# A change to a kernel

A Trainium2 kernel in Tile for eight cores. Each change is traced through the code before it is run; then its result is given, and at the end why.

## The inputs

From the reference program:

~~~python
D_MODEL = 2048
BATCH = 1
SEQ = 256
DEPTH = 1
D_MIX = D_MODEL
ATTN_WIDTH = D_MIX // 2
HGRN_WIDTH = D_MIX - ATTN_WIDTH
ATTN_HEAD_DIM = 128
N_ATTN_HEADS = ATTN_WIDTH // ATTN_HEAD_DIM
HGRN_HEAD_DIM = 128
N_HGRN_HEADS = HGRN_WIDTH // HGRN_HEAD_DIM
IN_COLS = 3 * ATTN_WIDTH + 4 * HGRN_WIDTH
MOBA_BLOCK = 256
MOBA_TOPK = 3
MOBA_Q_BLOCK = 64
HGRN_CHUNK = 64
N_GROUPS = 4
EXPERTS_PER_GROUP = 4
N_EXPERTS = N_GROUPS * EXPERTS_PER_GROUP
TOPK_IN_GROUP = 2
D_EXPERT = D_MODEL // 2
RMS_EPS = 1e-6
kernel_name = "hymba_moba_hgrn2_hmoe_block"
_drawn_inputs = setup_float32
def setup_float32(seed: int = 0) -> dict:
    key = jax.random.key(0)
    ks = jax.random.split(key, 16)
    f32 = jnp.float32
    def nrm(k, shape, scale):
        return jax.random.normal(k, shape, f32) * scale
    return {
        "x": nrm(ks[0], (BATCH, SEQ, D_MODEL), 1.0),
        "norm_mix_g": 1.0 + nrm(ks[1], (DEPTH, D_MODEL), 0.02),
        "w_in": nrm(ks[2], (DEPTH, D_MODEL, IN_COLS), D_MODEL ** -0.5),
        "hgrn_lb_logits": nrm(ks[3], (DEPTH + 1, HGRN_WIDTH), 0.5),
        "hgrn_out_norm_g": 1.0 + nrm(ks[4], (DEPTH, HGRN_HEAD_DIM), 0.02),
        "w_out": nrm(ks[5], (DEPTH, D_MIX, D_MODEL), D_MIX ** -0.5),
        "norm_ffn_g": 1.0 + nrm(ks[6], (DEPTH, D_MODEL), 0.02),
        "w_group_router": nrm(ks[7], (DEPTH, D_MODEL, N_GROUPS), D_MODEL ** -0.5),
        "b_group_router": nrm(ks[8], (DEPTH, N_GROUPS), 0.01),
        "w_expert_router": nrm(ks[9], (DEPTH, N_GROUPS, D_MODEL, EXPERTS_PER_GROUP), D_MODEL ** -0.5),
        "b_expert_router": nrm(ks[10], (DEPTH, N_GROUPS, EXPERTS_PER_GROUP), 0.01),
        "w_gate": nrm(ks[11], (DEPTH, N_EXPERTS, D_MODEL, D_EXPERT), D_MODEL ** -0.5),
        "w_up": nrm(ks[12], (DEPTH, N_EXPERTS, D_MODEL, D_EXPERT), D_MODEL ** -0.5),
        "w_down": nrm(ks[13], (DEPTH, N_EXPERTS, D_EXPERT, D_MODEL), D_EXPERT ** -0.5),
        "final_norm_g": 1.0 + nrm(ks[14], (D_MODEL,), 0.02),
    }
def setup_float32(seed=0):
    import zlib
    import numpy as np
    out = dict(_drawn_inputs(seed))
    spreads = {}
    factors = {'hgrn_out_norm_g': 3.393,
     'b_group_router': 6.41,
     'b_expert_router': 21.365,
     'final_norm_g': 7.759,
     'norm_ffn_g': 4.038}
    for name, (base, spread) in spreads.items():
        noise = np.random.default_rng([zlib.crc32(name.encode()), seed]).standard_normal(out[name].shape)
        drawn = base * np.exp(spread * noise) if base else spread * noise
        out[name] = __import__('jax').numpy.asarray(drawn.astype(out[name].dtype))
    for name, factor in factors.items():
        out[name] = (out[name] * factor).astype(out[name].dtype)
    return out
def setup_inputs():
    return {k: jnp.asarray(v).astype(jnp.bfloat16) for k, v in setup_float32(0).items()}
~~~

## The kernel

This version passes the check below.

~~~python
import numpy as np
from concourse import mybir, bass
BF = mybir.dt.bfloat16
F16 = mybir.dt.float16
F32 = mybir.dt.float32
U8 = mybir.dt.uint8
I32 = mybir.dt.int32
ALU = mybir.AluOpType
ACTF = mybir.ActivationFunctionType
AX = mybir.AxisListType
N_CORES = 8
T = 256
D = 2048
H = 128
EPS = 1e-6
KT = D // 128
FE = 1024
FT = FE // 128
CAP = 64
INFLIGHT = 4
NEG = -1e30
GROUPS = [list(range(N_CORES))]
def input_shard_spec():
    A = ("core_a", "core_b", "hbm")
    return {
        "w_gate": (None, A, None, None),
        "w_up": (None, A, None, None),
        "w_down": (None, A, None, None),
        "w_out": (None, None, A),
        "hgrn_lb_logits": (None, A),
        "w_group_router": (None, A, None),
        "w_expert_router": (None, None, A, None),
    }
def kernel(tc, ins, outs):
    nc = tc.nc
    vec, act, pool, pe, sp = nc.vector, nc.scalar, nc.gpsimd, nc.tensor, nc.sync
    pid_sp = sp.partition_id()
    pid_v = vec.partition_id()
    pid_pe = pe.partition_id()
    core = np.zeros((N_CORES, 128, 2), np.float32)
    for r in range(N_CORES):
        core[r, :, 0] = 2.0 ** (-(r + 1))
        core[r, :, 1] = 1.0 if r == 0 else 0.0
    dco = nc.inline_tensor(core, name="cstco")
    x_d = ins["x"][0].rearrange("(p n) d -> p n d", n=2)
    win_d = ins["w_in"][0].rearrange("(k p) c -> p k c", p=128)
    out_d = outs[0][0].rearrange("(p n) d -> p n d", n=2)
    NX = T - CAP
    ET = mybir.EngineType
    with (
        tc.manual_schedule(engines={ET.PE, ET.Activation, ET.DVE, ET.Pool, ET.SP}),
        tc.sbuf_pool(name="keep", bufs=1) as keep,
        tc.sbuf_pool(name="wgu", bufs=1) as wgu,
        tc.psum_pool(name="ps", bufs=8) as psp,
    ):
        def bank(shape, dt=F32):
            return psp.tile(shape, dt, tag="bank", name="bank")
        cco = keep.tile([128, 2], F32, name="cco")
        on = keep.tile([128, 128], BF, name="on")
        idb = keep.tile([128, 128], BF, name="idb")
        id16 = keep.tile([128, 128], F16, name="id16")
        id32 = keep.tile([128, 128], F32, name="id32")
        on32 = keep.tile([128, 128], F32, name="on32")
        us = keep.tile([128, 128], BF, name="us")
        iota = keep.tile([128, T], F16, name="iota")
        rev = keep.tile([128, 4], F32, name="rev")
        epsb = keep.tile([128, 1], F32, name="epsb")
        rv = keep.tile([1, 2048 + 128 + 20], BF, name="rv")
        gb = keep.tile([128, D], BF, name="gb")
        def rsqrt(dst, src):
            act.activation(dst, src, ACTF.Ln, bias=epsb[:, 0:1])
            act.activation(dst, dst, ACTF.Exp, scale=-0.5)
        wmoe = {}
        chain = []
        todo = []
        def sync_after(i, j, why):
            tc.add_manual_dep(
                i.ins, j.ins.name,
                mybir.DependencyInfo(mybir.DependencyClass.Sync, mybir.DependencyReason.DATA),
                reason=why,
            )
        def issue(n, after=None):
            for _ in range(min(n, len(todo))):
                mk, src = todo.pop(0)
                i = sp.dma_start(out=mk(), in_=src)
                chain.append(i)
                if len(chain) > INFLIGHT:
                    sync_after(i, chain[-1 - INFLIGHT], "bound the loads in flight")
                if after is not None:
                    sync_after(i, after, "leave the DMA engines to this send")
                    after = None
        def load_gu(nm, e, pl):
            src = ins[nm][0, e].rearrange("(k p) f -> p k f", p=128)
            for fp in range(4):
                for kh in range(2):
                    def mk(key=(nm, e, fp, kh), tag=f"{nm}{e}{fp}{kh}"):
                        wmoe[key] = pl.tile([128, 8, 256], BF, name=tag, tag=tag)
                        return wmoe[key][:]
                    todo.append((mk, src[:, 8 * kh:8 * kh + 8, 256 * fp:256 * fp + 256]))
        wz = keep.tile([128, 512], BF, name="wz")
        def warm(n, w=512):
            pw = bank([128, 512])
            for _ in range(n):
                pe.matmul(pw[:, 0:w], lhsT=on[:], rhs=wz[:, 0:w], start=True, stop=True)
        x1all = keep.tile([128, 8, 2, 256], BF, name="x1all")
        x1mine = keep.tile([128, 2, 256], BF, name="x1mine")
        lgmine = keep.tile([128, 2, 21], F32, name="lgmine")
        lgall = keep.tile([128, 8, 2, 21], F32, name="lgall")
        bias20 = keep.tile([128, 20], F32, name="bias20")
        g2T = keep.tile([128, KT], F32, name="g2T")
        with tc.sbuf_pool(name="ph1", bufs=1) as ph:
            wc = ph.tile([128, KT, 384], BF, name="wc", tag="wc")
            hT = ph.tile([128, KT, T], F16, name="hT", tag="hT")
            NL = 8
            kqt = ph.tile([128, 2, NL, T], F16, name="kqt")
            junk = ph.tile([128, 2, D], BF, name="junk", tag="jx")
            sdist = ph.tile([128, 2, T], F32, name="sdist")
            psnd = ph.tile([128, 8, T], F16, name="psnd", tag="psnd")
            prcv = ph.tile([128, 8 * T], F16, name="prcv")
            xt = ph.tile([128, 2, D], BF, name="xt")
            wa = ph.tile([128, KT, 256], BF, name="wa", tag="wa")
            wb = ph.tile([128, KT, 256], BF, name="wb", tag="wb")
            rows = ph.tile([16, 128], BF, name="rows")
            pool.dma_start(out=rows[0:16, :], in_=ins["norm_mix_g"][0].rearrange("(k p) -> k p", p=128))
            for c in range(4):
                (sp, act)[c % 2].dma_start(out=xt[:, :, c * 512:c * 512 + 512], in_=x_d[:, :, c * 512:c * 512 + 512])
            rows2 = ph.tile([18, 128], BF, name="rows2")
            act.dma_start(out=rows2[0:16, :], in_=ins["norm_ffn_g"][0].rearrange("(k p) -> k p", p=128))
            act.dma_start(out=rows2[16:18, :], in_=ins["hgrn_lb_logits"][:, :])
            act.preload_act_table_set("natural_log_exp_and_others")
            pid_a = act.partition_id()
            cb = pid_sp * 896
            for h in range(2):
                sp.dma_start(out=wa[:, 8 * h:8 * h + 8, :], in_=win_d[:, 8 * h:8 * h + 8, bass.ds(cb, 256)])
            sp.dma_start(out=wb[:], in_=win_d[:, :, bass.ds(cb + 256, 256)])
            for h in range(2):
                sp.dma_start(out=wc[:, 8 * h:8 * h + 8, :], in_=win_d[:, 8 * h:8 * h + 8, bass.ds(cb + 512, 384)])
            wsl = [wa[:, :, 0:128], wa[:, :, 128:256], wb[:, :, 0:128], wb[:, :, 128:256]] + [wc[:, :, i * 128:i * 128 + 128] for i in range(3)]
            sp.dma_start(out=cco[:], in_=dco[bass.ds(pid_sp, 1), :, :].rearrange("a p c -> (a p) c"))
            sp.dma_start(out=rv[0:1, 0:D], in_=ins["final_norm_g"][:].unsqueeze(0))
            sp.dma_start(out=rv[0:1, D:D + 128], in_=ins["hgrn_out_norm_g"][:, :])
            sp.dma_start(out=rv[0:1, D + 128:D + 132], in_=ins["b_group_router"][:, :])
            sp.dma_start(out=rv[0:1, D + 132:D + 148], in_=ins["b_expert_router"][0].rearrange("g e -> (g e)").unsqueeze(0))
            load_gu("w_gate", 0, wgu)
            load_gu("w_up", 0, wgu)
            load_gu("w_gate", 1, wgu)
            issue(5)
            blkA = tc.collective(replica_groups=GROUPS, shared_outs=[prcv[:]], sems=1)
            cc = blkA.__enter__()
            pool.memset(on[:], 1.0)
            pool.affine_select(idb[:], on[:], [[-1, 128]], ALU.is_equal, 0.0, base=0, channel_multiplier=1)
            pool.memset(epsb[:], EPS)
            pool.memset(wz[:], 0.0)
            pool.memset(on32[:], 1.0)
            pool.affine_select(id32[:], on32[:], [[-1, 128]], ALU.is_equal, 0.0, base=0, channel_multiplier=1)
            pool.tensor_copy(id16[:], id32[:])
            pool.memset(psnd[:], 0.0)
            pool.affine_select(us[:], on[:], [[1, 128]], ALU.is_gt, 0.0, base=0, channel_multiplier=-1)
            for i in range(4):
                pool.memset(rev[:, i:i + 1], 4.0 - i)
            pool.iota(iota[:], [[1, T]], base=0, channel_multiplier=0, allow_small_or_imprecise_dtypes=True)
            kt_, qt_ = kqt[:, 0], kqt[:, 1]
            pool.memset(kqt[:], 0.0)
            a16 = [ph.tile([128, 128], F16, name=f"a16{i}") for i in range(3)]
            ti = ph.tile([128, 2, 128], I32, name="ti")
            pool.iota(ti[:, 0, :], [[1, 128]], base=0, channel_multiplier=0)
            pool.iota(ti[:, 1, :], [[0, 128]], base=0, channel_multiplier=1)
            pool.iota(sdist[:], [[-128, 2], [1, T]], base=0, channel_multiplier=-1, allow_small_or_imprecise_dtypes=True)
            gl = ph.tile([128, 36], F32, name="gl")
            def norm_rows(src, c0, nr):
                pr = bank([128, 18], BF)
                pe.transpose(pr[:, 0:nr], src[0:nr, :], idb[0:nr, 0:nr])
                vec.tensor_copy(gl[:, c0:c0 + nr], pr[:, 0:nr])
            norm_rows(rows, 0, 16)
            for k in range(KT):
                pt = bank([128, 2, 128], BF)
                for n in range(2):
                    pe.transpose(pt[:, n, :], xt[:, n, k * 128:(k + 1) * 128], idb[:])
                dst = hT[:, k, :].rearrange("d (j n) -> d n j", n=2)
                if k % 2:
                    act.activation(dst, pt[:], ACTF.Copy, scale=gl[:, k:k + 1])
                else:
                    vec.tensor_scalar(dst, pt[:], gl[:, k:k + 1], None, ALU.mult)
            ssq = ph.tile([128, 2], F32, name="ssq")
            rstd = ph.tile([128, 2], F32, name="rstd")
            act.activation(junk[:, 0, :], xt[:, 0, :], ACTF.Square, scale=D ** -0.5, accum_out=ssq[:, 0:1])
            vec.scalar_tensor_tensor(junk[:, 1, :], xt[:, 1, :], 1.0 / D, xt[:, 1, :], ALU.mult, ALU.mult, accum_out=ssq[:, 1:2])
            rsqrt(rstd[:], ssq[:])
            dg = ph.tile([128, 2, 128], F32, name="dg")
            for n in range(2):
                vec.tensor_scalar(dg[:, n, :], id32[:], rstd[:, n:n + 1], None, ALU.mult)
            rstdB = ph.tile([128, T], F32, name="rstdB")
            norm_rows(rows2, 16, 18)
            lbt = ph.tile([128, 4], F32, name="lbt")
            vec.tensor_scalar(lbt[:, 0:1], gl[:, 32:33], gl[:, 33:34], None, ALU.subtract)
            vec.tensor_scalar(lbt[:, 0:1], lbt[:, 0:1], -80.0, 80.0, ALU.max, ALU.min)
            act.activation(lbt[:, 1:2], lbt[:, 0:1], ACTF.Exp, scale=-1.0)
            vec.tensor_scalar(lbt[:, 2:3], lbt[:, 1:2], 1.0, None, ALU.add)
            vec.reciprocal(lbt[:, 2:3], lbt[:, 2:3])
            vec.tensor_tensor(lbt[:, 3:4], lbt[:, 1:2], lbt[:, 2:3], ALU.mult)
            vec.tensor_copy(g2T[:], gl[:, 16:32])
            vec.tensor_tensor(ti[:, 0, :], ti[:, 0, :], ti[:, 1, :], ALU.bitwise_xor)
            lvl = ph.tile([128, 8, 128], U8, name="lvl")
            for lv in range(2, 9):
                vec.tensor_scalar(lvl[:, lv - 1, :], ti[:, 0, :], 256 >> lv, None, ALU.is_lt)
            pps = [bank([128, T]) for _ in range(7)]
            def proj(j, k0, k1):
                for k in range(k0, k1):
                    pe.matmul(pps[j][:], lhsT=wsl[j][:, k, :], rhs=hT[:, k, :], start=(k == 0), stop=(k == KT - 1))
            proj(0, 0, 8)
            proj(1, 0, 8)
            proj(0, 8, 16)
            proj(1, 8, 16)
            prb = bank([128, 2, 128])
            for n in range(2):
                pe.matmul(prb[:, n, :], lhsT=on32[:], rhs=dg[:, n, :], start=True, stop=True)
            vec.tensor_copy(rstdB[:].rearrange("d (j n) -> d n j", n=2), prb[:])
            pool.tensor_scalar(sdist[:], sdist[:], cco[:, 0:1], None, ALU.mult)
            pool.affine_select(sdist[:], sdist[:], [[128, 2], [-1, T]], ALU.is_ge, NEG, base=0, channel_multiplier=1)
            gnb = ph.tile([128, 148], F32, name="gnb")
            for j in range(7):
                if j >= 2:
                    proj(j, 0, 16)
                slot = (pid_v * -1 + (j + 8)) & 7
                ev = vec.tensor_tensor(psnd[:, bass.ds(slot, 1), :].rearrange("p a t -> p (a t)"), pps[j][:], rstdB[:], ALU.mult)
                if j == 4:
                    pgb = bank([128, 148])
                    pe.matmul(pgb[:], lhsT=on[0:1, :], rhs=rv[0:1, D:D + 148], start=True, stop=True)
                    act.activation(gnb[:], pgb[:], ACTF.Copy)
                    pool.tensor_copy(bias20[:], gnb[:, 128:148])
            (s0,) = cc.sems
            i0 = cc.remote_dma_broadcast_einops(prcv[:].rearrange("p (r f) -> p r f", r=8), psnd[:], remote_sem=s0, rearrange="R p S f -> S p R f")
            cc.wait_inc(s0, i0, acquire=[prcv[:]])
            blkA.__exit__(None, None, None)
            oall = ph.tile([128, 2, 8, T], F16, name="oall", tag="wb")
            blkB = tc.collective(replica_groups=GROUPS, shared_outs=[oall[:], x1all[:], lgall[:]], sems=4)
            cc = blkB.__enter__()
            wo = ph.tile([128, 2, 8, 256], BF, name="wo", tag="wa")
            wr = ph.tile([128, 5, 2, 4], BF, name="wr")
            g2o = ph.tile([128, 2], BF, name="g2o")
            todo[:0] = [((lambda a=a: wo[:, a, :, :]), ins["w_out"][0, a * 1024:(a + 1) * 1024].rearrange("(r p) c -> p r c", p=128)) for a in range(2)]
            issue(1, ev)
            sp.dma_start(out=wr[:, 0, :, :], in_=ins["w_group_router"][0].rearrange("(p j) e -> p j e", j=2))
            sp.dma_start(out=wr[:, 1:5, :, :], in_=ins["w_expert_router"][0].rearrange("g (p j) e -> p g j e", j=2))
            sp.dma_start(out=g2o[:], in_=ins["norm_ffn_g"][0][bass.ds(pid_sp * 256, 256)].rearrange("(p j) -> p j", j=2))
            issue(8)
            def got(t, pid, a=0, w=T):
                slot = ((pid + (t + 1)) >> 3).with_bounds(min_val=0, max_val=1) + t
                return prcv[:, bass.ds(slot * T + a, w)]
            wrf = ph.tile([128, 2, 20], F32, name="wrf")
            g2of = ph.tile([128, 2], F32, name="g2of")
            def f32t(nm):
                return ph.tile([128, T], F32, name=nm)
            fl = ph.tile([128, 8, T], F32, name="fl", tag="jx")
            ef, eq, l1, l2, l3, r1, kk, qq = (fl[:, i, :] for i in range(8))
            bc = f32t("bc")
            r2 = ph.tile([128, T], F32, name="r2", tag="r2")
            fc = ph.tile([128, 2, T], F16, name="fc")
            jks = ph.tile([128, 256], BF, name="jks")
            vec.tensor_scalar(fc[:, 0, :], got(4, pid_v), -80.0, None, ALU.max)
            vec.tensor_scalar(fc[:, 1, :], got(3, pid_v), -80.0, None, ALU.max)
            act.activation(ef, fc[:, 0, :], ACTF.Exp, scale=-1.0)
            act.activation(l2, ef, ACTF.Ln, bias=1.0)
            act.activation(l1, ef, ACTF.Ln, scale=lbt[:, 2:3], bias=1.0)
            act.activation(eq, fc[:, 1, :], ACTF.Exp, scale=-1.0)
            act.activation(l3, eq, ACTF.Ln, bias=1.0)
            act.activation(r1, l2, ACTF.Exp, scale=-1.0)
            act.activation(r2[:], l3, ACTF.Exp, scale=-1.0)
            sc = ph.tile([128, 2, T], F32, name="sc")
            mx = ph.tile([128, 2], F32, name="mx")
            sm = ph.tile([128, 2], F32, name="sm")
            pr16 = ph.tile([128, 2, T], F16, name="pr16")
            for n in range(2):
                w = 128 * (n + 1)
                pss = bank([128, T])
                pe.matmul(pss[:, 0:w], lhsT=got(0, pid_pe, n * 128, 128), rhs=got(1, pid_pe, 0, w), start=True, stop=True)
                vec.scalar_tensor_tensor(sc[:, n, 0:w], pss[:, 0:w], H ** -0.5, sdist[:, n, 0:w], ALU.mult, ALU.add)
            ptv = bank([128, 6, 128], F16)
            for n in range(2):
                pe.transpose(ptv[:, n, :], got(2, pid_pe, n * 128, 128), id16[:])
                pe.transpose(ptv[:, 2 + n, :], got(5, pid_pe, n * 128, 128), id16[:])
                pe.transpose(ptv[:, 4 + n, :], got(6, pid_pe, n * 128, 128), id16[:])
            vec.tensor_tensor_scan(bc[:], l1, l2, 0.0, ALU.add, ALU.subtract)
            k16 = ph.tile([128, T], F16, name="k16")
            q16 = ph.tile([128, T], F16, name="q16")
            LV = (1, 2, 3, 4, 5, 6, 7, 0)
            dd = ph.tile([128, NL, T], F32, name="dd", tag="wc")
            ee = ph.tile([128, NL, T], F32, name="ee", tag="hT")
            def hv(a, lv):
                return a.rearrange("p (k h j) -> p k h j", h=2, j=(T >> lv) // 2)
            def decay(i):
                lv = LV[i]
                hb = (T >> lv) // 2
                bv = hv(bc[:], lv)
                mid = bv[:, :, 0, hb - 1:hb].broadcast_to([128, bv.shape[1], hb])
                dv = hv(dd[:, i, :], lv)
                vec.tensor_tensor(dv[:, :, 1, :], bv[:, :, 1, :], mid, ALU.subtract)
                (vec if i % 4 == 0 else pool).tensor_tensor(dv[:, :, 0, :], mid, bv[:, :, 0, :], ALU.subtract)
                if i % 2:
                    act.activation(ee[:, i - 1:i + 1, :], dd[:, i - 1:i + 1, :], ACTF.Exp)
            def scaled(i):
                lv = LV[i]
                vec.tensor_tensor(hv(qt_[:, i, :], lv)[:, :, 1, :], hv(ee[:, i, :], lv)[:, :, 1, :], hv(qq, lv)[:, :, 1, :], ALU.mult)
                (vec if i % 4 == 0 else pool).tensor_tensor(hv(kt_[:, i, :], lv)[:, :, 0, :], hv(ee[:, i, :], lv)[:, :, 0, :], hv(kk, lv)[:, :, 0, :], ALU.mult)
            vv = ph.tile([128, 4, 128], F16, name="vv")
            va16, v16 = vv[:, 0:2, :], vv[:, 2:4, :]
            decay(0)
            decay(1)
            vec.scalar_tensor_tensor(kk, ef, lbt[:, 3:4], r1, ALU.mult, ALU.mult)
            vec.tensor_tensor(qq, got(3, pid_v), r2[:], ALU.mult)
            decay(2)
            decay(3)
            for n in range(2):
                w = 128 * (n + 1)
                vec.tensor_reduce(mx[:, n:n + 1], sc[:, n, 0:w], AX.X, ALU.max, negate=True)
                act.activation(sc[:, n, 0:w], sc[:, n, 0:w], ACTF.Exp, bias=mx[:, n:n + 1], accum_out=sm[:, n:n + 1])
            decay(4)
            decay(5)
            for i in range(4):
                scaled(i)
            decay(6)
            decay(7)
            act.activation(vv[:], ptv[:, 0:4, :], ACTF.Copy)
            act.activation(k16[:], kk, ACTF.Copy)
            act.activation(q16[:], qq, ACTF.Copy)
            for i in range(4, 8):
                scaled(i)
            def score(s):
                pa = bank([128, 2, 128])
                for i in range(2):
                    sl = slice(i * 128, i * 128 + 128)
                    if s == 7:
                        pe.matmul(pa[:, i, :], lhsT=k16[:, sl], rhs=q16[:, sl], start=True, stop=True)
                    else:
                        pe.matmul(pa[:, i, :], lhsT=kt_[:, s, sl], rhs=qt_[:, s, sl], start=True, stop=True)
                for i in range(2):
                    if s == 0:
                        act.activation(a16[i][:], pa[:, i, :], ACTF.Copy)
                    else:
                        vec.copy_predicated(a16[i][:], lvl[:, s, :], pa[:, i, :])
            for s in range(3):
                score(s)
            vec.reciprocal(sm[:], sm[:])
            for n in range(2):
                w = 128 * (n + 1)
                vec.tensor_scalar(pr16[:, n, 0:w], sc[:, n, 0:w], sm[:, n:n + 1], None, ALU.mult)
            ppt = bank([128, 3, 128], F16)
            pe.transpose(ppt[:, 0, :], pr16[:, 0, 0:128], id16[:])
            pe.transpose(ppt[:, 1, :], pr16[:, 1, 0:128], id16[:])
            pe.transpose(ppt[:, 2, :], pr16[:, 1, 128:256], id16[:])
            pT = ph.tile([128, 3, 128], F16, name="pT")
            act.activation(pT[:], ppt[:], ACTF.Copy)
            for s in range(3, 5):
                score(s)
                warm(1, 256)
            poa = bank([128, 2, 128])
            pe.matmul(poa[:, 0, :], lhsT=va16[:, 0, :], rhs=pT[:, 0, :], start=True, stop=True)
            pe.matmul(poa[:, 1, :], lhsT=va16[:, 0, :], rhs=pT[:, 1, :], start=True, stop=False)
            pe.matmul(poa[:, 1, :], lhsT=va16[:, 1, :], rhs=pT[:, 2, :], start=False, stop=True)
            oa = ph.tile([128, T], F16, name="oa")
            act.activation(oa[:], poa[:].rearrange("p n t -> p (n t)"), ACTF.Copy)
            s0, s1, s2, s3 = cc.sems
            i0 = cc.remote_dma_broadcast_einops(oall[:, 0, :, :], oa[:], remote_sem=s0, repeat="R p f -> S p R f")
            gc = ph.tile([128, 2, H], F32, name="gc", tag="r2")
            eg = ph.tile([128, 2, H], F32, name="eg")
            sg = ph.tile([128, 2, H], F32, name="sg")
            vec.tensor_scalar(gc[:], ptv[:, 4:6, :], -80.0, None, ALU.max)
            act.activation(eg[:], gc[:], ACTF.Exp, scale=-1.0)
            act.activation(eg[:], eg[:], ACTF.Ln, bias=1.0)
            act.activation(eg[:], eg[:], ACTF.Exp, scale=-1.0)
            vec.tensor_tensor(sg[:], ptv[:, 4:6, :], gnb[:, 0:128].unsqueeze(1).broadcast_to([128, 2, H]), ALU.mult)
            for s in range(5, 8):
                score(s)
                warm(1, 256)
            pc = bank([128, 128])
            pe.matmul(pc[:], lhsT=kt_[:, 7, 0:128], rhs=qt_[:, 7, 128:256], start=True, stop=True)
            act.activation(a16[2][:], pc[:], ACTF.Copy)
            por = bank([128, 2, H])
            pe.matmul(por[:, 0, :], lhsT=a16[0][:], rhs=v16[:, 0, :], start=True, stop=True)
            pe.matmul(por[:, 1, :], lhsT=a16[2][:], rhs=v16[:, 0, :], start=True, stop=False)
            pe.matmul(por[:, 1, :], lhsT=a16[1][:], rhs=v16[:, 1, :], start=False, stop=True)
            warm(4)
            vec.tensor_tensor(sg[:], sg[:], eg[:], ALU.mult)
            pool.tensor_copy(g2of[:], g2o[:])
            for j in range(2):
                pool.tensor_scalar(wrf[:, j, :].rearrange("p (a e) -> p a e", e=4), wr[:, :, j, :], g2of[:, j:j + 1], None, ALU.mult)
            ors = ph.tile([128, 2], F32, name="ors")
            on16 = ph.tile([128, 2, H], F16, name="on16")
            for n in range(2):
                act.activation(jks[:, 0:H], por[:, n, :], ACTF.Square, scale=H ** -0.5, accum_out=ors[:, n:n + 1])
            rsqrt(ors[:], ors[:])
            for n in range(2):
                vec.scalar_tensor_tensor(on16[:, n, :], por[:, n, :], ors[:, n:n + 1], sg[:, n, :], ALU.mult, ALU.mult)
            pot = bank([128, 2, 128], F16)
            for n in range(2):
                pe.transpose(pot[:, n, :], on16[:, n, :], id16[:])
            orr = ph.tile([128, T], F16, name="orr")
            ev = vec.tensor_copy(orr[:], pot[:].rearrange("p n t -> p (n t)"))
            i1 = cc.remote_dma_broadcast_einops(oall[:, 1, :, :], orr[:], remote_sem=s1, repeat="R p f -> S p R f")
            issue(2, ev)
            cc.wait_inc(s0, i0, acquire=[oall[:, 0, :, :]])
            cc.wait_inc(s1, i1, acquire=[oall[:, 1, :, :]])
            x1fT = ph.tile([128, 2, 2, 256], F32, name="x1fT", tag="psnd")
            x1f = x1fT[:, 0]
            x1T = x1fT[:, 1].rearrange("p n (j c) -> p n j c", j=2)
            x1p = [bank([128, 256]), bank([128, 256])]
            for a in range(2):
                for n in range(2):
                    for r in range(8):
                        lhs = oall[:, a, r, :].rearrange("p (j n) -> p n j", n=2)[:, n, :]
                        pe.matmul(x1p[n][:], lhsT=lhs, rhs=wo[:, a, r, :], start=(a == 0 and r == 0), stop=(a == 1 and r == 7))
            plg = bank([128, 2, 20])
            ptt = []
            for n in range(2):
                vec.tensor_tensor(x1f[:, n, :], x1p[n][:], xt[:, n, bass.ds(pid_v * 256, 256)], ALU.add)
                ptt.append(bank([128, 2, 128]))
                for j in range(2):
                    pe.transpose(ptt[n][:, j, :], x1f[:, n, :].rearrange("p (c j) -> p j c", j=2)[:, j, :], id32[:])
                act.activation(x1mine[:, n, :], x1f[:, n, :], ACTF.Copy)
            i2 = cc.remote_dma_broadcast_einops(x1all[:], x1mine[:], remote_sem=s2, repeat="R p n f -> S p R n f")
            for n in range(2):
                vec.tensor_copy(x1T[:, n, :, :], ptt[n][:])
                act.activation(jks[:], x1f[:, n, :], ACTF.Square, scale=D ** -0.5, accum_out=lgmine[:, n, 20:21])
                for j in range(2):
                    pe.matmul(plg[:, n, :], lhsT=x1T[:, n, j, :], rhs=wrf[:, j, :], start=(j == 0), stop=(j == 1))
            ev = vec.tensor_copy(lgmine[:, :, 0:20], plg[:])
            i3 = cc.remote_dma_broadcast_einops(lgall[:], lgmine[:], remote_sem=s3, repeat="R p n f -> S p R n f")
            issue(4, ev)
            cc.wait_inc(s2, i2, acquire=[x1all[:]])
            cc.wait_inc(s3, i3, acquire=[lgall[:]])
            blkB.__exit__(None, None, None)
        with tc.sbuf_pool(name="moe", bufs=1, reuse_waits="tile") as mp:
            warm(12)
            load_gu("w_up", 1, mp)
            CH = ((0, 512), (512, 512), (1024, 512), (1536, 256), (1792, 256))
            nfree = 0
            for c, (c0, cw) in enumerate(CH):
                nh = cw // 256
                fs = FT // nh
                for e in range(2):
                    src = ins["w_down"][0, e].rearrange("(k p) d -> p k d", p=128)
                    for h in range(nh):
                        pl, tg = wgu, ("w_gate0" if nfree < 8 else "w_up0") + f"{nfree % 8 // 2}{nfree % 2}"
                        nfree += 1
                        def mk(e=e, c=c, h=h, pl=pl, tg=tg, fs=fs, cw=cw):
                            w = pl.tile([128, fs, cw], BF, name=f"wd{e}{c}{h}", tag=tg)
                            for f in range(fs):
                                wmoe["w_down", e, c, h * fs + f] = w[:, f, :]
                            return w[:]
                        todo.append((mk, src[:, h * fs:(h + 1) * fs, c0:c0 + cw]))
            issue(len(todo))
            def mt(nm, *sh):
                return mp.tile([128, *sh], F32, name=nm)
            lgs = mt("lgs", 2, 21)
            vec.tensor_reduce(lgs[:], lgall[:].rearrange("p r n f -> p n f r"), AX.X, ALU.add)
            rs = mt("rs", 2)
            rsqrt(rs[:], lgs[:, :, 20])
            lg = mt("lg", 2, 20)
            for n in range(2):
                vec.scalar_tensor_tensor(lg[:, n, :], lgs[:, n, 0:20], rs[:, n:n + 1], bias20[:], ALU.mult, ALU.add)
            lge = lg[:, :, 4:20].rearrange("p n (g e) -> p n g e", e=4)
            lgg = lg[:, :, 0:4]
            rev4 = rev[:].unsqueeze(1).unsqueeze(1).broadcast_to([128, 2, 4, 4])
            rev2 = rev[:].unsqueeze(1).broadcast_to([128, 2, 4])
            def b4(a):
                return a.unsqueeze(3).broadcast_to([128, 2, 4, 4])
            def b2(a):
                return a.unsqueeze(2).broadcast_to([128, 2, 4])
            m1, n1, m2, n2 = (mt(nm, 2, 4) for nm in ("m1", "n1", "m2", "n2"))
            s1_, s2_, el2, c2 = (mt(nm, 2, 4, 4) for nm in ("s1_", "s2_", "el2", "c2"))
            gm, gn_ = mt("gm", 2), mt("gn_", 2)
            gs, ge = mt("gs", 2, 4), mt("ge", 2, 4)
            TT = vec.tensor_tensor
            vec.tensor_reduce(m1[:], lge, AX.X, ALU.max)
            vec.tensor_reduce(gm[:], lgg, AX.X, ALU.max)
            TT(s1_[:], lge, b4(m1[:]), ALU.is_equal)
            TT(gs[:], lgg, b2(gm[:]), ALU.is_equal)
            TT(s1_[:], s1_[:], rev4, ALU.mult)
            TT(gs[:], gs[:], rev2, ALU.mult)
            vec.tensor_reduce(n1[:], s1_[:], AX.X, ALU.max)
            vec.tensor_reduce(gn_[:], gs[:], AX.X, ALU.max)
            TT(s1_[:], s1_[:], b4(n1[:]), ALU.is_equal)
            TT(gs[:], gs[:], b2(gn_[:]), ALU.is_equal)
            vec.scalar_tensor_tensor(el2[:], s1_[:], NEG, lge, ALU.mult, ALU.add)
            TT(ge[:], lgg, b2(gm[:]), ALU.subtract)
            vec.tensor_reduce(m2[:], el2[:], AX.X, ALU.max)
            TT(s2_[:], el2[:], b4(m2[:]), ALU.is_equal)
            e2 = mt("e2", 2, 4)
            TT(e2[:], m2[:], m1[:], ALU.subtract)
            TT(s2_[:], s2_[:], rev4, ALU.mult)
            act.activation(ge[:], ge[:], ACTF.Exp)
            act.activation(e2[:], e2[:], ACTF.Exp)
            vec.tensor_reduce(n2[:], s2_[:], AX.X, ALU.max)
            TT(s2_[:], s2_[:], b4(n2[:]), ALU.is_equal)
            TT(c2[:], s1_[:], s2_[:], ALU.add)
            def own(a):
                return a[:].rearrange("p n g e -> p n (g e)")[:, :, bass.ds(pid_v * 2, 2)]
            def ownb(a):
                return a[:, :, bass.ds((pid_v >> 1).with_bounds(min_val=0, max_val=3), 1)].broadcast_to([128, 2, 2])
            selb = mp.tile([128, 6], BF, name="selb")
            vec.memset(selb[:, 0:2], 0.0)
            TT(selb[:, 2:6].rearrange("p (n e) -> p n e", e=2), own(c2), ownb(gs), ALU.mult)
            ppos = bank([128, 4])
            pe.matmul(ppos[:], lhsT=us[:], rhs=selb[:, 2:6], start=True, stop=False)
            pe.matmul(ppos[:], lhsT=on[:], rhs=selb[:, 0:4], start=False, stop=True)
            pcnt = bank([128, 2])
            pe.matmul(pcnt[:], lhsT=on[:], rhs=selb[:, 2:4], start=True, stop=False)
            pe.matmul(pcnt[:], lhsT=on[:], rhs=selb[:, 4:6], start=False, stop=True)
            posm = mt("posm", 4)
            vec.tensor_scalar(posm[:], selb[:, 2:6], -1000.0, 1000.0, ALU.mult, ALU.add)
            TT(posm[:], posm[:], ppos[:], ALU.add)
            oh = mp.tile([128, 4, CAP], F16, name="oh")
            pgm = mp.tile([128, 2, 128], F16, name="pgm")
            pcm = mp.tile([128, 2, 128], F16, name="pcm")
            TT(oh[:], iota[:, 0:CAP].unsqueeze(1).broadcast_to([128, 4, CAP]), posm[:].unsqueeze(2).broadcast_to([128, 4, CAP]), ALU.is_equal)
            for n in range(2):
                vec.tensor_scalar(pgm[:, n, :], oh[:, 2 * n:2 * n + 2, :].rearrange("p a s -> p (a s)"), rs[:, n:n + 1], None, ALU.mult)
            hg = mp.tile([128, KT, 128], F16, name="hg", tag="hg")
            for k4 in range(KT // 4):
                pgt = bank([128, 4, 128])
                for kk_ in range(4):
                    k = k4 * 4 + kk_
                    r, hf = k // 2, k % 2
                    for n in range(2):
                        pe.matmul(pgt[:, kk_, :], lhsT=x1all[:, r, n, hf * 128:hf * 128 + 128], rhs=pgm[:, n, :], start=(n == 0), stop=(n == 1))
                for kk_ in range(4):
                    k = k4 * 4 + kk_
                    if k % 2:
                        act.activation(hg[:, k, :], pgt[:, kk_, :], ACTF.Copy, scale=g2T[:, k:k + 1])
                    else:
                        vec.tensor_scalar(hg[:, k, :], pgt[:, kk_, :], g2T[:, k:k + 1], None, ALU.mult)
            gw = mt("gw", 2)
            vec.tensor_reduce(gw[:], ge[:], AX.X, ALU.add)
            w1, w2 = mt("w1", 2, 4), mt("w2", 2, 4)
            vec.scalar_tensor_tensor(w1[:], e2[:], 1.0, b2(gw[:]), ALU.add, ALU.mult)
            vec.reciprocal(w1[:], w1[:])
            TT(w2[:], e2[:], w1[:], ALU.mult)
            ocmb, oc2 = mt("ocmb", 2, 2), mt("oc2", 2, 2)
            TT(ocmb[:], own(s1_), ownb(w1), ALU.mult)
            TT(oc2[:], own(s2_), ownb(w2), ALU.mult)
            TT(ocmb[:], ocmb[:], oc2[:], ALU.add)
            TT(ocmb[:], ocmb[:], ownb(gs), ALU.mult)
            for n in range(2):
                TT(pcm[:, n, :].rearrange("p (e s) -> p e s", e=2), oh[:, 2 * n:2 * n + 2, :], ocmb[:, n, :].unsqueeze(2).broadcast_to([128, 2, CAP]), ALU.mult)
            base = mp.tile([128, 2, D], BF, name="base", tag="base")
            for n in range(2):
                act.activation(base[:, n, :].rearrange("p (r c) -> p r c", r=8), x1all[:, :, n, :], ACTF.Copy, scale=cco[:, 1:2])
            cnti = mp.tile([128, 3], I32, name="cnti")
            vec.tensor_copy(cnti[:, 0:2], pcnt[:])
            vec.tensor_tensor(cnti[:, 2:3], cnti[:, 0:1], cnti[:, 1:2], ALU.max)
            hid = mp.tile([128, 2, FT, CAP], BF, name="hid")
            for e in range(2):
                gu = []
                for nm in ("w_gate", "w_up"):
                    pgu = bank([128, FT, CAP])
                    for f in range(FT):
                        for k in range(KT):
                            pe.matmul(pgu[:, f, :], lhsT=wmoe[nm, e, f // 2, k // 8][:, k % 8, f % 2 * 128:f % 2 * 128 + 128], rhs=hg[:, k, e * CAP:(e + 1) * CAP],
                                      start=(k == 0), stop=(k == KT - 1))
                    gu.append(pgu)
                    if e == 0 and nm == "w_gate":
                        pct = bank([128, 2, 128], F16)
                        for n in range(2):
                            pe.transpose(pct[:, n, :], pcm[:, n, :], id16[:])
                        cT = mp.tile([128, 2, 128], F16, name="cT")
                        vec.tensor_copy(cT[:], pct[:])
                    if nm == "w_gate":
                        sl_ = mp.tile([128, FT, CAP], F32, name="silu", tag="silu")
                        vec.tensor_scalar(sl_[:], pgu[:], -80.0, None, ALU.max)
                        act.activation(sl_[:], sl_[:], ACTF.Exp, scale=-1.0)
                        act.activation(sl_[:], sl_[:], ACTF.Ln, bias=1.0)
                        act.activation(sl_[:], sl_[:], ACTF.Exp, scale=-1.0)
                        vec.tensor_tensor(sl_[:], pgu[:], sl_[:], ALU.mult)
                if e == 0:
                    for i in range(4):
                        pgb = bank([128, 512])
                        pe.matmul(pgb[:], lhsT=on[0:1, :], rhs=rv[0:1, i * 512:(i + 1) * 512], start=True, stop=True)
                        act.activation(gb[:, i * 512:(i + 1) * 512], pgb[:], ACTF.Copy)
                vec.tensor_tensor(hid[:, e], sl_[:], gu[1][:], ALU.mult)
            def overflow(op):
                for e in range(2):
                    pgx = op.tile([128, 2, NX], F16, name="pgx", tag="pgx")
                    pcx = op.tile([128, 2, NX], F16, name="pcx", tag="pcx")
                    for n in range(2):
                        i = 2 * n + e
                        vec.tensor_scalar(pgx[:, n, :], iota[:, CAP:T], posm[:, i:i + 1], rs[:, n:n + 1], ALU.is_equal, ALU.mult)
                        vec.tensor_scalar(pcx[:, n, :], iota[:, CAP:T], posm[:, i:i + 1], ocmb[:, n, e:e + 1], ALU.is_equal, ALU.mult)
                    hgx = op.tile([128, KT, NX], F16, name="hgx", tag="hgx")
                    for k in range(KT):
                        pgt = bank([128, NX])
                        for n in range(2):
                            pe.matmul(pgt[:], lhsT=x1all[:, k // 2, n, k % 2 * 128:k % 2 * 128 + 128], rhs=pgx[:, n, :], start=(n == 0), stop=(n == 1))
                        vec.tensor_scalar(hgx[:, k, :], pgt[:], g2T[:, k:k + 1], None, ALU.mult)
                    pcT = op.tile([128, 2, 2, 128], F16, name="pcT", tag="pcT")
                    pa = bank([128, 2, 128], F16)
                    pb = bank([64, 2, 128], F16)
                    for n in range(2):
                        pe.transpose(pa[:, n, :], pcx[:, n, 0:128], id16[:])
                        pe.transpose(pb[:, n, :], pcx[:, n, 128:NX], id16[:])
                    vec.tensor_copy(pcT[:, 0], pa[:])
                    vec.tensor_copy(pcT[0:64, 1], pb[:])
                    hidx = op.tile([128, FT, NX], BF, name="hidx", tag="hidx")
                    for f in range(FT):
                        ps = []
                        for nm in ("w_gate", "w_up"):
                            w = op.tile([128, KT, 128], BF, name="wx", tag="x" + nm)
                            pool.dma_start(out=w[:], in_=ins[nm][0, e].rearrange("(k p) f -> p k f", p=128)[:, :, f * 128:f * 128 + 128])
                            p = bank([128, NX])
                            for k in range(KT):
                                pe.matmul(p[:], lhsT=w[:, k, :], rhs=hgx[:, k, :], start=(k == 0), stop=(k == KT - 1))
                            ps.append(p)
                        t = op.tile([128, NX], F32, name="tx", tag="tx")
                        vec.tensor_scalar(t[:], ps[0][:], -80.0, None, ALU.max)
                        act.activation(t[:], t[:], ACTF.Exp, scale=-1.0)
                        act.activation(t[:], t[:], ACTF.Ln, bias=1.0)
                        act.activation(t[:], t[:], ACTF.Exp, scale=-1.0)
                        vec.tensor_tensor(t[:], ps[0][:], t[:], ALU.mult)
                        vec.tensor_tensor(hidx[:, f, :], ps[1][:], t[:], ALU.mult)
                    for c in range(8):
                        cs = slice(c * 256, c * 256 + 256)
                        w = op.tile([128, FT, 256], BF, name="wx", tag="xw_down")
                        pool.dma_start(out=w[:], in_=ins["w_down"][0, e].rearrange("(k p) d -> p k d", p=128)[:, :, cs])
                        yx = op.tile([128, 2, 256], BF, name="yx", tag="yx")
                        for h, m in ((0, 128), (1, 64)):
                            py = bank([m, 256])
                            for f in range(FT):
                                pe.matmul(py[:], lhsT=hidx[:, f, h * 128:h * 128 + m], rhs=w[:, f, :], start=(f == 0), stop=(f == FT - 1))
                            vec.tensor_copy(yx[0:m, h, :], py[:])
                        for n in range(2):
                            po = bank([128, 256])
                            pe.matmul(po[:], lhsT=pcT[:, 0, n, :], rhs=yx[:, 0, :], start=True, stop=False)
                            pe.matmul(po[:], lhsT=pcT[0:64, 1, n, :], rhs=yx[0:64, 1, :], start=False, stop=True)
                            vec.tensor_tensor(base[:, n, cs], base[:, n, cs], po[:], ALU.add)
            cnt = nc.values_load(cnti[0:1, 2:3], min_val=0, max_val=T, skip_runtime_bounds_check_because="a count of the 256 tokens")
            with tc.If(cnt > CAP):
                with tc.sbuf_pool(name="ovf", bufs=1) as op:
                    overflow(op)
            tp_ = tc.sbuf_pool(name="tail", bufs=1, reuse_waits="tile")
            tp = tp_.__enter__()
            def tt(nm, *sh):
                return tp.tile([128, *sh], F32, name=nm)
            NCH = len(CH)
            selm = tp.tile([128, 16], BF, name="selm")
            selw = tt("selw", 16)
            vec.tensor_reduce(selw[:], idb[:].rearrange("p (r a) -> p a r", a=16), AX.X, ALU.add)
            vec.tensor_copy(selm[:], selw[:])
            snd = [tp.tile([128, 2, cw], BF, name=f"snd{c}") for c, (c0, cw) in enumerate(CH)]
            rcv = [tp.tile([128, 2, cw], BF, name=f"rcv{c}") for c, (c0, cw) in enumerate(CH)]
            own_ = [tp.tile([16, 2, cw], BF, name=f"own{c}", tag=f"own{c % 2}") for c, (c0, cw) in enumerate(CH)]
            fin = [tp.tile([128, 2, cw], BF, name=f"fin{c}") for c, (c0, cw) in enumerate(CH)]
            ssf = tt("ssf", 2, NCH)
            jk = tp.tile([128, 512], F32, name="jk")
            jl = tp.tile([128, 512], BF, name="jl")
            cc2 = tc.collective(replica_groups=GROUPS, shared_outs=[t[:] for t in rcv + fin], sems=2 * NCH)
            cc = cc2.__enter__()
            sa, sg_ = cc.sems[:NCH], cc.sems[NCH:]
            prs = {}
            def reduce_mm(c):
                c0, cw = CH[c]
                prs[c] = [bank([16, cw]), bank([16, cw])]
                for n in range(2):
                    pe.matmul(prs[c][n][:], lhsT=selm[:], rhs=rcv[c][:, n, :], start=True, stop=True)
            def reduce_send(c):
                vec.tensor_copy(own_[c][:, 0, :], prs[c][0][:])
                act.activation(own_[c][:, 1, :], prs[c][1][:], ACTF.Copy)
                i0 = cc.remote_dma_broadcast_einops(fin[c][:], own_[c][:], remote_sem=sg_[c], repeat="R a n f -> S (R a) n f")
                cc.wait_inc(sg_[c], i0, acquire=[fin[c][:]])
            def sumsq_chunk(c):
                c0, cw = CH[c]
                act.activation(jk[:, 0:cw], fin[c][:, 0, :], ACTF.Square, scale=D ** -0.5, accum_out=ssf[:, 0, c:c + 1])
                vec.scalar_tensor_tensor(jl[:, 0:cw], fin[c][:, 1, :], 1.0 / D, fin[c][:, 1, :], ALU.mult, ALU.mult, accum_out=ssf[:, 1, c:c + 1])
                vec.tensor_tensor(fin[c][:], fin[c][:], gb[:, c0:c0 + cw].unsqueeze(1).broadcast_to([128, 2, cw]), ALU.mult)
            pys = {}
            def down(c, e):
                c0, cw = CH[c]
                if e == 0:
                    pys[c] = bank([128, cw])
                for f in range(FT):
                    pe.matmul(pys[c][e * 64:(e + 1) * 64, :], lhsT=hid[:, e, f, :], rhs=wmoe["w_down", e, c, f],
                              start=(f == 0), stop=(f == FT - 1))
            yvs = {}
            def evac(c):
                c0, cw = CH[c]
                yvs[c] = tp.tile([128, cw], BF, name="yv", tag=f"yv{c % 2}")
                hw = cw // 2
                act.activation(yvs[c][:, 0:hw], pys[c][:, 0:hw], ACTF.Copy)
                vec.tensor_copy(yvs[c][:, hw:cw], pys[c][:, hw:cw])
            def send(c):
                c0, cw = CH[c]
                for n in range(2):
                    po = bank([128, cw])
                    pe.matmul(po[:], lhsT=idb[:], rhs=base[:, n, c0:c0 + cw], start=True, stop=False)
                    pe.matmul(po[:], lhsT=cT[:, n, :], rhs=yvs[c][:], start=False, stop=True)
                    if n:
                        act.activation(snd[c][:, n, :], po[:], ACTF.Copy)
                    else:
                        vec.tensor_copy(snd[c][:, n, :], po[:])
                i0 = cc.remote_dma_broadcast_einops(rcv[c][:], snd[c][:], remote_sem=sa[c], rearrange="R (S a) n f -> S (R a) n f")
                cc.wait_inc(sa[c], i0, acquire=[rcv[c][:]])
            for c in range(5):
                down(c, 0)
                down(c, 1)
                evac(c)
                if c >= 2:
                    reduce_mm(c - 2)
                send(c)
                if c >= 2:
                    reduce_send(c - 2)
                if c == 4:
                    sumsq_chunk(0)
            reduce_mm(3)
            reduce_send(3)
            sumsq_chunk(1)
            reduce_mm(4)
            reduce_send(4)
            sumsq_chunk(2)
            sumsq_chunk(3)
            sumsq_chunk(4)
            cc2.__exit__(None, None, None)
            tot = tt("tot", 2)
            vec.tensor_reduce(tot[:], ssf[:], AX.X, ALU.add)
            rsqrt(tot[:], tot[:])
            res = mp.tile([128, 2, D], BF, name="res", tag="base")
            for n in range(2):
                for c, (c0, cw) in enumerate(CH):
                    if c < 2 + n:
                        vec.tensor_scalar(res[:, n, c0:c0 + cw], fin[c][:, n, :], tot[:, n:n + 1], None, ALU.mult)
                    else:
                        act.activation(res[:, n, c0:c0 + cw], fin[c][:, n, :], ACTF.Copy, scale=tot[:, n:n + 1])
                    if c in (1, 4):
                        h = c // 4 * 1024
                        sp.dma_start(out=out_d[:, n, h:h + 1024], in_=res[:, n, h:h + 1024])
            tp_.__exit__(None, None, None)
~~~

## The check

Each version is built for the chip and then run in the instruction-level simulator with its race detector on. The run must end, and the outputs must be finite and agree with the reference within bounds. A version can fail by a data race, a semaphore race, a deadlock, NaN or inf, wrong values, a read of memory that it has not written, or a refusal by the build. The simulator fills memory that was never written with NaN and refuses most reads of bytes that still belong to an earlier tile. Tile gives a tile its slot at its first write; tiles of one tag take their slots in the order in which the code first writes them, while other ready work may be reordered; a deadlock over slots is found when the kernel is built. The race detector takes semaphore waits and drains, with what follows from them, as order. Queue order serves between TensorE's matmuls and transposes, except in the row-tile case below; on another engine it does not order a compute instruction's write after an earlier compute instruction's read, whatever the distance. It also counts as data races, when nothing orders them, two engines on one PSUM bank and 32-partition quadrant, reads included; two matmuls from different row tiles of one tiling mode into one bank and quadrant; and two Pool instructions in which different Q7 cores both read or both write the same 16 partitions, the cores being counted from each operand's start partition. A wait on an engine's compute instruction covers its earlier compute instructions. Most reads of SBUF or PSUM bytes last written under another tensor's name are refused, padding included.

## Change 1, to the kernel above

~~~diff
--- before.py
+++ after.py
@@ -4,6 +4,7 @@
 F16 = mybir.dt.float16
 F32 = mybir.dt.float32
 U8 = mybir.dt.uint8
+U16 = mybir.dt.uint16
 I32 = mybir.dt.int32
 ALU = mybir.AluOpType
 ACTF = mybir.ActivationFunctionType
@@ -646,11 +647,10 @@
             vec.tensor_copy(selm[:], selw[:])
             snd = [tp.tile([128, 2, cw], BF, name=f"snd{c}") for c, (c0, cw) in enumerate(CH)]
             rcv = [tp.tile([128, 2, cw], BF, name=f"rcv{c}") for c, (c0, cw) in enumerate(CH)]
-            own_ = [tp.tile([16, 2, cw], BF, name=f"own{c}", tag=f"own{c % 2}") for c, (c0, cw) in enumerate(CH)]
-            fin = [tp.tile([128, 2, cw], BF, name=f"fin{c}") for c, (c0, cw) in enumerate(CH)]
-            ssf = tt("ssf", 2, NCH)
-            jk = tp.tile([128, 512], F32, name="jk")
-            jl = tp.tile([128, 512], BF, name="jl")
+            own_ = [tp.tile([16, 2, cw + 2], U16, name=f"own{c}", tag=f"own{c % 2}") for c, (c0, cw) in enumerate(CH)]
+            fin = [tp.tile([128, 2, cw + 2], U16, name=f"fin{c}") for c, (c0, cw) in enumerate(CH)]
+            ssf = tt("ssf", 2)
+            jk = tp.tile([16, 512], BF, name="jk")
             cc2 = tc.collective(replica_groups=GROUPS, shared_outs=[t[:] for t in rcv + fin], sems=2 * NCH)
             cc = cc2.__enter__()
             sa, sg_ = cc.sems[:NCH], cc.sems[NCH:]
@@ -661,15 +661,19 @@
                 for n in range(2):
                     pe.matmul(prs[c][n][:], lhsT=selm[:], rhs=rcv[c][:, n, :], start=True, stop=True)
             def reduce_send(c):
-                vec.tensor_copy(own_[c][:, 0, :], prs[c][0][:])
-                act.activation(own_[c][:, 1, :], prs[c][1][:], ACTF.Copy)
+                c0, cw = CH[c]
+                for n in range(2):
+                    vec.tensor_tensor(own_[c][:, n, 0:cw].bitcast(BF), prs[c][n][:], gb[0:16, c0:c0 + cw], ALU.mult)
+                    act.activation(jk[:, 0:cw], prs[c][n][:], ACTF.Square, scale=D ** -0.5, accum_out=own_[c][:, n, cw:cw + 2].bitcast(F32))
                 i0 = cc.remote_dma_broadcast_einops(fin[c][:], own_[c][:], remote_sem=sg_[c], repeat="R a n f -> S (R a) n f")
                 cc.wait_inc(sg_[c], i0, acquire=[fin[c][:]])
-            def sumsq_chunk(c):
-                c0, cw = CH[c]
-                act.activation(jk[:, 0:cw], fin[c][:, 0, :], ACTF.Square, scale=D ** -0.5, accum_out=ssf[:, 0, c:c + 1])
-                vec.scalar_tensor_tensor(jl[:, 0:cw], fin[c][:, 1, :], 1.0 / D, fin[c][:, 1, :], ALU.mult, ALU.mult, accum_out=ssf[:, 1, c:c + 1])
-                vec.tensor_tensor(fin[c][:], fin[c][:], gb[:, c0:c0 + cw].unsqueeze(1).broadcast_to([128, 2, cw]), ALU.mult)
+            def sumsq(c):
+                cw = CH[c][1]
+                part = fin[c][:, :, cw:cw + 2].bitcast(F32).rearrange("p n a -> p (n a)")
+                if c == 0:
+                    vec.tensor_copy(ssf[:], part)
+                else:
+                    vec.tensor_tensor(ssf[:], ssf[:], part, ALU.add)
             pys = {}
             def down(c, e):
                 c0, cw = CH[c]
@@ -706,28 +710,23 @@
                 send(c)
                 if c >= 2:
                     reduce_send(c - 2)
-                if c == 4:
-                    sumsq_chunk(0)
             reduce_mm(3)
             reduce_send(3)
-            sumsq_chunk(1)
             reduce_mm(4)
             reduce_send(4)
-            sumsq_chunk(2)
-            sumsq_chunk(3)
-            sumsq_chunk(4)
+            for c in range(5):
+                sumsq(c)
             cc2.__exit__(None, None, None)
             tot = tt("tot", 2)
-            vec.tensor_reduce(tot[:], ssf[:], AX.X, ALU.add)
-            rsqrt(tot[:], tot[:])
+            rsqrt(tot[:], ssf[:])
             res = mp.tile([128, 2, D], BF, name="res", tag="base")
             for n in range(2):
                 for c, (c0, cw) in enumerate(CH):
-                    if c < 2 + n:
-                        vec.tensor_scalar(res[:, n, c0:c0 + cw], fin[c][:, n, :], tot[:, n:n + 1], None, ALU.mult)
+                    if c < 3:
+                        vec.tensor_scalar(res[:, n, c0:c0 + cw], fin[c][:, n, 0:cw].bitcast(BF), tot[:, n:n + 1], None, ALU.mult)
                     else:
-                        act.activation(res[:, n, c0:c0 + cw], fin[c][:, n, :], ACTF.Copy, scale=tot[:, n:n + 1])
-                    if c in (1, 4):
-                        h = c // 4 * 1024
-                        sp.dma_start(out=out_d[:, n, h:h + 1024], in_=res[:, n, h:h + 1024])
+                        act.activation(res[:, n, c0:c0 + cw], fin[c][:, n, 0:cw].bitcast(BF), ACTF.Copy, scale=tot[:, n:n + 1])
+                    if (n, c) in ((0, 0), (0, 4), (1, 1), (1, 4)):
+                        h0, h1 = {(0, 0): (0, 512), (0, 4): (512, D), (1, 1): (0, 1024), (1, 4): (1024, D)}[n, c]
+                        sp.dma_start(out=out_d[:, n, h0:h1], in_=res[:, n, h0:h1])
             tp_.__exit__(None, None, None)
~~~

### Trace

**Step 1. The hunks in order.**
- A dtype name `U16` is added.
- `own_` and `fin` become `U16` with `cw + 2` columns; `own_` keeps tags own0/own1. `ssf` shrinks to [128, 2], `jk` becomes [16, 512] BF, and `jl` goes.
- `reduce_send` multiplies by `gb[0:16]` on the Vector engine and squares on ScalarE. Both read `prs[c][n]`, and the partial sum goes into the last two columns.
- `sumsq_chunk` is replaced by `sumsq`, which adds the received partial sums.
- The five calls now all stand behind `reduce_send(4)`; those for chunks 0 and 1 stood earlier before.
- `tensor_reduce` goes; `rsqrt` reads `ssf`. The output loop reads `fin` through `bitcast(BF)`, splits engines at `c < 3`, and stores in four new ranges.

**Step 2. Layout and alignment.** For cw = 512 a row of `own_[c]` is 2 × 514 uint16, 2056 bytes. The sum for n = 0 sits at byte 1024. For n = 1 it sits at 1028 + 1024 = 2052. For cw = 256 the offsets are 512 and 516 + 512 = 1028. All are multiples of 4, which meets the Trainium skill's "SBUF — State Buffer" rule that an operand starts at a multiple of its element size. `own_[c][:, n, cw:cw + 2].bitcast(F32)` becomes [16, 1], the shape an accumulator output has elsewhere (`ssq[:, 0:1]`). The BF view keeps cw columns.

**Step 3. The float view of `fin`.** `fin[c][:, :, cw:cw + 2]` is [128, 2, 2] with an n step of 514 elements (258 for the short chunks). As F32 it is [128, 2, 1] with n step 257 (129), offset 256 (128), row 514 (258). Every number divides evenly. Then `rearrange("p n a -> p (n a)")` merges n, step 257, with a of size 1. Is the merge expressible? The result is two elements 257 apart, a single step and count, so a pattern exists. Whether the builder's merge ignores a size-1 inner dimension is not on the printed lines. The merge `"p a t -> p (a t)"` on `psnd` has its size-1 dimension outside, so it does not prove this one. Some refusal risk remains.

**Step 4. Is every byte that is sent written?** The send reads all of `own_[c][:]`. Columns 0..cw-1 come from `vec.tensor_tensor`, columns cw and cw+1 from the accumulator output, for n = 0 and n = 1. That fills 2 × (cw + 2) columns on 16 partitions. `own2` reuses the slot of `own0`, both 2056 bytes; `own4` reuses it with 1032 bytes, and its view is again written in full under its own name. `repeat="R a n f -> S (R a) n f"` gives 8 × 16 = 128 rows with f = cw + 2 on both sides, so `fin[c]` is filled entirely.

**Step 5. Two readers of one PSUM bank.** For c = 0, n = 0, the Vector engine reads `prs[0][0]` and ScalarE reads the same bank and quadrant. The Trainium skill's "PSUM — Partial Sum Buffer" says even read against read collides. Are they ordered? Tile serializes a same-bank pair of two engines within a tensor, so the activation gets a wait on the multiply. `evac` relies on the same tracking: ScalarE and the Vector engine read the two halves of `pys[c]`, one bank. The n = 1 pair uses another tile, and two live tiles never share a bank. The pair is therefore ordered at c = 0, c = 2 and c = 4 alike; it costs time only.

**Step 6. Operands.** The multiply has one PSUM input (F32) and one SBUF input (BF) from partition 0, output in SBUF: legal, with only one PSUM tensor input. `gb[0:16, c0:c0 + cw]` is written by the four ScalarE copies in the e == 0 pass, long before; Tile orders that read. `gb` came from a ones matmul over `rv`, so all rows hold the gain, and any 16 serve. Square is already used after the same table preload. The accumulator is F32, so no low-precision accumulation arises. `jk` is written only by ScalarE and never read.

**Step 7. Slots and banks.** Does any slot cycle appear? Trip c takes one bank in `down`, two in `reduce_mm`, two in `send`: five of eight, in the same first-write order as before. `prs` is now released after both readers rather than one each. On the Vector engine the order is multiply n=0, multiply n=1; on ScalarE square n=0, square n=1. Each square waits on the multiply of its own bank, and no multiply waits on a square of its own chunk. `own2`'s first write waits for `own0`'s send, which needs only earlier instructions. No cycle.

**Step 8. Semaphores.** `sg_[c]` still has one send and one `wait_inc` per chunk, 10 semaphores for sa and sg. The calls to `sumsq` follow all five waits, each with `acquire=[fin[c][:]]`. The removed `sumsq_chunk` carried no wait of its own. ScalarE's first reads of `fin[3]` and `fin[4]` now come after `cc2.__exit__`; the acquire is on the tile, and Tile tracks it for any engine.

**Step 9. Values.** `selm[p, a]` is 1 where p mod 16 = a, so `prs[c][n]` holds complete sums for 16 rows. The square with scale D**-0.5 sums x²/D over the chunk's columns. Chunks cover 512 + 512 + 512 + 256 + 256 = 2048, so five additions give the full mean square per row and n. The first trip copies, and trips 1 to 4 add in place elementwise, so `ssf` is never read unwritten. The gain does not enter the square. `rsqrt(tot[:], ssf[:])` adds epsilon, then exp(-0.5 ln). The result is x·g·rstd, with one BF rounding fewer than before.

Does a float's bit pattern in the extra columns get read as BF? The two consumers slice `0:cw`, so no.

**Step 10. Stores and space.** n = 0: after c = 0 store 0:512; after c = 4 store 512:2048. n = 1: after c = 1 store 0:1024; after c = 4 store 1024:2048. Each range is written before its store, by both engines where c ≥ 3, and Tile orders this. `res` reuses `base`, last read by `send`'s matmuls, as the tag requires. Space falls: `jk` loses 1024 bytes, `jl` 1024, `ssf` shrinks, and the pads add a few bytes per tile.

**Step 11. Weighing.** No race, unwritten byte or wrong value was found. The riskiest new access is the pair of reads of one `prs` bank, closed by Tile's same-bank ordering. What remains is the builder's acceptance of the size-1 merge on `part` and of the bitcast views, which the printed lines do not settle but which describe plain patterns. The forecast is a pass.

Verdict before the run: it passes the check (chance of passing: 84 in 100).

### Result

The version passed the check.

## Why change 1 passed

A near version produced NaN or inf:

~~~text
concourse.bass_interp.WorkerFailure: Worker process crashed during simulation: 4 (exit code 1)
Worker 4 raised bass_rust.NonfiniteError: own1_2892 has 1 nan elements, 0.006079766536964981%
~~~

From that version to this one:

~~~diff
--- before.py
+++ after.py
@@ -5,4 +5,5 @@
 F32 = mybir.dt.float32
 U8 = mybir.dt.uint8
+U16 = mybir.dt.uint16
 I32 = mybir.dt.int32
 ALU = mybir.AluOpType
@@ -647,6 +648,6 @@
             snd = [tp.tile([128, 2, cw], BF, name=f"snd{c}") for c, (c0, cw) in enumerate(CH)]
             rcv = [tp.tile([128, 2, cw], BF, name=f"rcv{c}") for c, (c0, cw) in enumerate(CH)]
-            own_ = [tp.tile([16, 2, cw + 2], BF, name=f"own{c}", tag=f"own{c % 2}") for c, (c0, cw) in enumerate(CH)]
-            fin = [tp.tile([128, 2, cw + 2], BF, name=f"fin{c}") for c, (c0, cw) in enumerate(CH)]
+            own_ = [tp.tile([16, 2, cw + 2], U16, name=f"own{c}", tag=f"own{c % 2}") for c, (c0, cw) in enumerate(CH)]
+            fin = [tp.tile([128, 2, cw + 2], U16, name=f"fin{c}") for c, (c0, cw) in enumerate(CH)]
             ssf = tt("ssf", 2)
             jk = tp.tile([16, 512], BF, name="jk")
@@ -663,5 +664,5 @@
                 c0, cw = CH[c]
                 for n in range(2):
-                    vec.tensor_tensor(own_[c][:, n, 0:cw], prs[c][n][:], gb[0:16, c0:c0 + cw], ALU.mult)
+                    vec.tensor_tensor(own_[c][:, n, 0:cw].bitcast(BF), prs[c][n][:], gb[0:16, c0:c0 + cw], ALU.mult)
                     act.activation(jk[:, 0:cw], prs[c][n][:], ACTF.Square, scale=D ** -0.5, accum_out=own_[c][:, n, cw:cw + 2].bitcast(F32))
                 i0 = cc.remote_dma_broadcast_einops(fin[c][:], own_[c][:], remote_sem=sg_[c], repeat="R a n f -> S (R a) n f")
@@ -723,7 +724,7 @@
                 for c, (c0, cw) in enumerate(CH):
                     if c < 3:
-                        vec.tensor_scalar(res[:, n, c0:c0 + cw], fin[c][:, n, 0:cw], tot[:, n:n + 1], None, ALU.mult)
+                        vec.tensor_scalar(res[:, n, c0:c0 + cw], fin[c][:, n, 0:cw].bitcast(BF), tot[:, n:n + 1], None, ALU.mult)
                     else:
-                        act.activation(res[:, n, c0:c0 + cw], fin[c][:, n, 0:cw], ACTF.Copy, scale=tot[:, n:n + 1])
+                        act.activation(res[:, n, c0:c0 + cw], fin[c][:, n, 0:cw].bitcast(BF), ACTF.Copy, scale=tot[:, n:n + 1])
                     if (n, c) in ((0, 0), (0, 4), (1, 1), (1, 4)):
                         h0, h1 = {(0, 0): (0, 512), (0, 4): (512, D), (1, 1): (0, 1024), (1, 4): (1024, D)}[n, c]
~~~

The new risk is packing a float32 into two 16-bit columns. `accum_out=own_[c][:, n, cw:cw + 2].bitcast(F32)` puts a partial sum's bits in the last two columns of a tile that is then sent whole. If the send reads the tile as BF, as `own_[c][:]` does when the tile is declared BF, each half of the float32 counts as a bfloat16. The low half holds arbitrary mantissa bits, and when its exponent field is all ones with a nonzero fraction it is a NaN, though the sum is finite.

The near version shows this. Its message blames `own1_2892` with 1 nan element, 0.006079766536964981%. The tile holds 16 × 2 × 514 = 16448 elements, and 1/16448 is that figure. So exactly one half-word looked like a NaN, likely a low half; the message does not give the column.

The line that prevents it is `own_ = [tp.tile([16, 2, cw + 2], U16, ...)]`, with `fin` likewise: an integer element cannot be a NaN. Finiteness is judged on each operand read, in the dtype of the view through which it is read, although the sums were written through an F32 view; the send's operand `own_[c][:]` takes no bitcast, so its view has the tile's declared 16-bit dtype, which agrees with the message's element count and with the repair. The data columns then need `.bitcast(BF)` on the write in `reduce_send` and on both reads into `res`, or the values would be taken as integers (not run). A push copies the bytes, and `sumsq` reads the pair back as F32. A chip run of the near version is not run; in the code shown, nothing uses those halves as bfloat16.

The trace in hindsight. The forecast was right, but the trace never named the finite check in the dtype of the view through which the send reads the tile, which is why `U16` is there. Step 9 came nearest, asking whether the bit pattern "get[s] read as BF", and closed it on consumers slicing `0:cw`; the near version has the same slices and failed. Steps 2 and 4 soundly closed alignment and the full write.

Step 7 is false in "Trip c takes one bank in `down`, two in `reduce_mm`, two in `send`: five of eight": `if c >= 2` guards `reduce_mm`, so trips 0 and 1 take three; trips 2 to 4 take five. Step 1 is false in "stores in four new ranges": the old code already stored 0:1024 and 1024:2048 for both n, so only the two ranges of n = 0 are new. Step 9's "five additions" are one copy and four additions, as its own later sentence says.

The doubts left open in steps 3 and 11, the size-1 merge on `part` and the bitcast views, are settled for the builder by the pass.

To carry over. When a change packs float32 bits into columns of a 16-bit tile, check the dtype of each view through which those columns are read: the simulator's finite check judges each element read under it, so an integer tile, sent without a bitcast and with matching float views at each use, avoids false NaNs.
